# A change to a kernel

A Trainium2 kernel in raw Bass. Each change is traced through the code before it is run; then its result is given, and at the end why.

## The inputs

From the reference program:

~~~python
D_MODEL = 1024
BATCH = 1
SEQ = 512
DEPTH = 1
GRID_W = 64
CTX_LEN = 256
N_ADA = 6
DIFF_HEADS = 8
DIFF_DH = 64
Q_W = 2 * DIFF_HEADS * DIFF_DH
K_W = 2 * DIFF_HEADS * DIFF_DH
V_W = DIFF_HEADS * 2 * DIFF_DH
ATTN_OUT = V_W
Q_BLK = 128
ROPE_BASE = 10000.0
SGU_CHUNK = 128
SGU_GROUPS = 8
SGU_W = 1024
SGU_GROUP_W = SGU_W // SGU_GROUPS
Z_W = 2 * SGU_W
GATE_W = 2 * D_MODEL
IN_W = Q_W + K_W + V_W + Z_W + GATE_W
PEER_HEADS = 8
PEER_N_KEYS = 128
PEER_N_EXPERTS = PEER_N_KEYS * PEER_N_KEYS
PEER_TOPK = 16
PEER_PK_DIM = 128
PEER_Q_DIM = 2 * PEER_PK_DIM
PEER_BLK = 128
RMS_EPS = 1e-6
DEPTH_2 = 2
N_MIXERS = 2
RWKV_HEAD = 64
RWKV_HEADS = D_MODEL // RWKV_HEAD
DECAY_LORA = 64
AAA_LORA = 64
MV_LORA = 32
GATE_LORA = 160
GN_EPS = 64e-5
N_RWKV_BRANCHES = 6
ATT_HEADS = 16
QK_HEAD = 64
V_HEAD = 64
Q_LORA = 256
KV_LORA = 128
IDX_HEADS = 8
IDX_DIM = 64
TOPK_MAX = 256
Q_BLOCK = 128
DSA_IN = Q_LORA + KV_LORA + IDX_DIM + IDX_HEADS
REL_BUCKETS = 32
REL_MAX_DIST = 128
def setup_inputs(seed=0):
    out = dict(first_inputs(seed))
    for name, value in second_inputs(seed + 1).items():
        if name != "x":
            out[name + "_2"] = value
    return out
def setup_inputs(seed=0):
    import zlib
    import numpy as np
    out = dict(_drawn_inputs(seed))
    spreads = {}
    factors = {'g_pre_mix': 4.968,
     'g_post_mix': 6.045,
     'g_post_ffn': 8.0,
     'b_gate': 8.0,
     'lambda_q1': 4.087,
     'lambda_q2': 8.0,
     'lambda_k2': 3.921,
     'subln_g': 7.364,
     'sgu_ln_g': 7.849,
     'sgu_ln_b': 7.892,
     'sgu_b': 7.763,
     'rwkv_w1_2': 5.348,
     'rwkv_w2_2': 5.242,
     'rwkv_a0_2': 5.475,
     'rwkv_k_k_2': 8.0,
     'rwkv_k_a_2': 5.014,
     'rwkv_lnx_g_2': 8.0,
     'rwkv_lnx_b_2': 8.0,
     'dsa_q_norm_g_2': 8.0,
     'dsa_kv_norm_g_2': 8.0,
     'dsa_kidx_g_2': 8.0,
     'dsa_kidx_b_2': 8.0,
     'ffn_conv_b_2': 5.959}
    for name, (base, spread) in spreads.items():
        noise = np.random.default_rng([zlib.crc32(name.encode()), seed]).standard_normal(out[name].shape)
        drawn = base * np.exp(spread * noise) if base else spread * noise
        out[name] = __import__('jax').numpy.asarray(drawn.astype(out[name].dtype))
    for name, factor in factors.items():
        out[name] = (out[name] * factor).astype(out[name].dtype)
    return out
~~~

## The kernel

This version passes the check below. Parts that the changes do not touch are left out, as marked.

~~~python
from contextlib import ExitStack, contextmanager
import numpy as np
import concourse.bass as bass
from concourse import mybir
F32 = mybir.dt.float32
F32R = mybir.dt.float32r
U32 = mybir.dt.uint32
ALU = mybir.AluOpType
ACT = mybir.ActivationFunctionType
AX = mybir.AxisListType
P = 128
D = 1024
T = 512
CTX = 256
KD = D // P
TT = T // P
W = 512
HEADS = 16
DH = 64
LK = T + CTX
# ... lines 21 to 57 left out
    return pool.tensor_tensor(out, out, mhalf, ALU.pow)
def over_partitions(row):
    return row.to_broadcast([P, row.shape[1]])
def product3(pe, out, left, right, start, stop):
# ... lines 62 to 67 stand in the diff
def split_lo(dve, split, i, acc, hi_done, copied):
    cols = slice(i * P, (i + 1) * P)
    dve.wait_ge(hi_done, i + 1)
    dve.tensor_tensor(split[1][:, :, cols], acc[:, i % 2], split[0][:, :, cols].bitcast(F32), ALU.subtract).then_inc(copied, 1)
def diff_attention(nc, d, split, kept, kept_loaded):
    VH = 8
    KT = LK // P
    SCALE = DH ** -0.5
    N = VH * TT
    with phase(nc, "small_loaded", "turned", "turn_copied",
# ... lines 78 to 85 left out
        q, k, ident = kept
# ... lines 87 to 98 left out
        st = sb("at_st", [P, N, 4])
        rs = sb("at_rs", [P, 2, N])
# ... lines 101 to 113 left out
        with nc.Block() as block:
# ... lines 115 to 120 left out
            def _(pool):
                steps = Steps(pool, pool_steps)
                steps(pool.memset(mhalf[:], -0.5))
                for i in range(TT):
                    pool.wait_ge(squared, N - TT + i + 1)
                    root_reciprocal(pool, steps, ss[:, i], ss[:, i], 1e-6, mhalf[:]).then_inc(rooted, 1)
            @block.tensor
            def _(pe):
                pe.wait_ge(keys_kept, 32)
                for n, (what, i) in enumerate(order):
# ... lines 131 to 135 left out
                    for c in range(KD):
                        mm = pe.transpose(tr[n % 2][:, c * P:(c + 1) * P], rows[:, c * P:(c + 1) * P], ident[:])
# ... lines 138 to 140 left out
                for n in range(N + 3):
                    if n < N:
# ... lines 143 to 151 left out
                    if 2 <= n <= N + 1:
# ... lines 153 to 156 left out
                        for c in range(KT):
                            mm = pe.transpose(tr[0][:, c * P:(c + 1) * P], a[:, m % 2, c * P:(c + 1) * P], ident[:])
# ... lines 159 to 171 left out
                pe.wait_ge(o_copied, N)
                for i in range(TT):
# ... lines 174 to 176 left out
                    for c in range(KD):
                        mm = pe.transpose(tr[i % 2][:, c * P:(c + 1) * P], o[:, i, c * P:(c + 1) * P], ident[:])
                    mm.then_inc(o_turned, 1)
            @block.scalar
            def _(act):
# ... lines 182 to 193 left out
                for n in range(N + 2):
                    if n < N:
# ... lines 196 to 209 left out
                for m in range(N - 4, N):
# ... lines 211 to 216 left out
            def _(dve):
# ... lines 218 to 249 left out
                for n in range(N):
# ... lines 251 to 262 left out
                combine(N - 1)
                for m in range(N - 4, N):
                    copy_o(m)
                dve.wait_ge(o_copied, N)
# ... lines 267 to 275 left out
def input_products(nc, d, kept, kept_loaded):
    RING, NB, G = 8, 16, 8
# ... lines 278 to 282 left out
    before = [sum(tiles[:b]) for b in range(NB + 1)]
# ... lines 284 to 289 left out
    with phase(nc, "r0_loaded", "r1_loaded", "r2_loaded", "r3_loaded", "r4_loaded", "r5_loaded", "r6_loaded", "r7_loaded",
               "s0_stored", "s1_stored", "s2_stored", "s3_stored", "s4_stored", "s5_stored", "s6_stored", "s7_stored",
               "small_loaded", "w_hi", "w_lo", "slice_used", "unit_done", "gelu_done", "averaged", "rooted", "v_done", "mixed",
# ... lines 293 to 300 left out
            small_loaded, w_hi, w_lo, slice_used, unit_done, gelu_done, averaged, rooted, v_done, mixed,
# ... lines 302 to 316 left out
        with ExitStack() as own:
            early, _ = tensors(nc, own)
            rows = early("ip_rows", [P, XT, D])
            xT = early("ip_xT", [P, KD, LK])
# ... lines 321 to 326 left out
        wh = sb("ip_wh", [P, RING, W], F32R)
# ... lines 328 to 338 left out
        ident = sb("ip_ident", [P, P])
# ... lines 340 to 353 left out
        acc = ps("ip_acc", [P, 8, W])
# ... lines 355 to 370 left out
        def free(eng, m):
            m -= 8
            if 0 <= m < bank_at[4]:
                eng.wait_ge(gelu_done, m + 1)
# ... lines 375 to 396 left out
        with nc.Block() as block:
            @block.sync
            def _(sp):
# ... lines 400 to 429 left out
                sp.dma_start(ident[:], d["ident"]).then_inc(c_loaded, 16)
# ... lines 431 to 439 left out
                for b in range(NB + 2):
                    for k in range(KD):
# ... lines 442 to 448 left out
                        if n == NB * KD - 1:
# ... lines 450 to 452 left out
                            sp.dma_start(kept[2][:], d["ident"]).then_inc(kept_loaded[0], 16)
# ... lines 454 to 466 left out
            def _(pe):
                def product(b):
                    xh, xl = s if b >= 14 else h
# ... lines 470 to 547 left out
            def _(act):
                def hi(n):
# ... lines 550 to 552 left out
                    act.activation(wh[:, n % RING], raw[:, n % RING], ACT.Copy).then_inc(w_hi, 1)
# ... lines 554 to 588 left out
                for b in range(NB):
# ... lines 590 to 592 left out
                    if b < 4:
                        for t in range(TT):
                            act.wait_ge(unit_done, before[b] + t + 1)
                            at = (D if b < 2 else 0) + b % 2 * W
                            act.activation(z[:, t, at:at + W], bank(bank_at[b] + t), ACT.Gelu).then_inc(gelu_done, 1)
# ... lines 598 to 628 left out
            def _(dve):
# ... lines 630 to 660 left out
                def add_mod(first, last):
                    dve.wait_ge(mod_turned, last // 4)
                    step(dve.tensor_tensor(vec[:, first:last], acc[:, 7, 2 * first:2 * last].rearrange("p (n u) -> p n u", u=2),
# ... lines 664 to 669 left out
                def lower_h(u, k):
                    at = xT[:, k, side(u)]
# ... lines 672 to 675 left out
                for m in range(AB):
                    dve.wait_ge(mod_summed, m + 1)
                    dve.tensor_copy(modr[:, m], acc[0:2, 4 + m % 2, :]).then_inc(mod_out, 1)
                    if m < 3:
                        for n in (2 * m, 2 * m + 1):
                            i = row_order[n]
                            dve.wait_ge(row_turned, n + 1)
                            dve.tensor_copy(xT[:, :, i * P:(i + 1) * P], row_turn(n)).then_inc(row_out, 1)
# ... lines 684 to 702 left out
                for i in range(TT):
                    v = z[:, i, D:2 * D]
                    dve.wait_ge(gelu_done, TT + i + 1)
# ... lines 706 to 719 left out
                for g in range(G):
                    at = slice(g * P, (g + 1) * P)
                    dve.wait_ge(mixed, g + 1)
                    dve.wait_ge(gelu_done, 4 * TT)
# ... lines 724 to 743 left out
def mix_and_query(nc, d, x, keys_in, keys_loaded):
    CR, QB = 16, 4
    with phase(nc, "a0_loaded", "a1_loaded", "a2_loaded", "a3_loaded", "o0_loaded", "o1_loaded", "c0_loaded", "c1_loaded", "c2_loaded",
               "c3_loaded", "a_hi", "a_lo", "o_hi", "o_lo", "c_hi", "c_lo", "gates_loaded", "x0_loaded", "x1_loaded", "x2_loaded",
               "vec_loaded", "a_done", "o_done", "c_used", "c_done", "combined", "rows_ready", "turned", "hi_done", "lo_done",
               "summed", "rooted", "y_read", "x_done", "x0_stored", "x1_stored", "x2_stored", "x3_stored", "out_ready", "q0_stored", "q1_stored", "q2_stored", "q3_stored",
# ... lines 750 to 753 left out
            summed, rooted, y_read, x_done, x0_stored, x1_stored, x2_stored, x3_stored, out_ready, q0_stored, q1_stored, q2_stored, q3_stored,
            row_kept, pool_steps, dve_steps), ExitStack() as ctx:
        sb, ps = tensors(nc, ctx)
        xh, xl = x
        xr = sb("mq_x", [P, D])
        rows = sb("mq_rows", [P, 2, D])
        gt = sb("mq_gt", [P, D])
# ... lines 761 to 765 left out
        ident = sb("mq_ident", [P, P])
# ... lines 767 to 783 left out
        acc = ps("mq_acc", [P, 8, W])
# ... lines 785 to 795 left out
        def pair(n):
            at = n % 4 * 2
            return acc[:, at:at + 2, :]
        def turn(n):
            return pair(n).rearrange("p b w -> p (b w)").rearrange("p (k t) -> p k t", k=KD)
        def query_bank(b, t):
            first = C[b] + (2 if b == 0 else 1) * (t // 2)
            return acc[:, first % 4 * 2 + t % 2, :]
# ... lines 804 to 809 left out
        with nc.Block() as block:
            @block.sync
            def _(sp):
# ... lines 813 to 835 left out
                def store_q(n):
                    b, t = divmod(n, TT)
                    sp.wait_ge(out_ready, n + 1)
# ... lines 839 to 895 left out
            def _(pe):
                def wide(n, i, k, hi, lo, done):
                    for half in range(2):
                        at = slice(half * W, (half + 1) * W)
                        mm = product3(pe, pair(n)[:, half, :], (xh[:, k, tok(i)], xl[:, k, tok(i)]),
# ... lines 901 to 911 left out
                def turn_rows(n, j):
                    pe.wait_ge(rows_ready, j + 1)
                    for k in range(KD):
                        mm = pe.transpose(turn(n)[:, k, :], rows[:, j % 2, k * P:(k + 1) * P], ident[:])
                    mm.then_inc(turned, 1)
                def query(b, t):
                    pe.wait_ge(lo_done, TT + t + 1)
                    for k in range(KD):
                        n = b * KD + k
                        pe.wait_ge(c_lo, n + 1)
                        mm = product3(pe, query_bank(b, t), (xh[:, k, tok(t)], xl[:, k, tok(t)]),
                                      (ch[:, n % CR], cl[:, n % CR]), k == 0, k == KD - 1)
                        if k == KD - 1:
# ... lines 925 to 930 stand in the diff
                    wide(A[1], 1, k, ah, al, a_done)
                branch(2)
                pe.wait_ge(vec_loaded, 96)
                turn_rows(T1[0], 0)
                turn_rows(T1[1], 1)
# ... lines 936 to 962 left out
                for b in range(1, QB):
                    for t in range(TT):
                        n = b * TT + t
                        if b == 1:
                            if t < 2:
                                pe.wait_ge(out_ready, t + 1)
                            else:
                                pe.wait_ge(lo_done, TT + 3)
                        elif b == 2:
                            if t < 2:
                                pe.wait_ge(out_ready, 2 + t + 1)
                            else:
                                pe.wait_ge(lo_done, TT + 4)
# ... lines 976 to 981 stand in the diff
                    act.wait_ge(a_loaded[k % 4], 16 * (k // 4 + 1))
                    act.activation(ah[:, k], araw[:, k % 4], ACT.Copy).then_inc(a_hi, 1)
                def o_split(k):
                    act.wait_ge(o_loaded[k % 2], 16 * (k // 2 + 1))
# ... lines 986 to 997 left out
                def copy_hi(n, i, j):
                    act.wait_ge(turned, j + 1)
                    act.activation(xh[:, :, tok(i)], turn(n), ACT.Copy).then_inc(hi_done, 1)
# ... lines 1001 to 1010 left out
                def copy_q(n):
# ... lines 1012 to 1018 left out
                    act.activation(stage[:, n % 4], query_bank(b, t), ACT.Copy).then_inc(out_ready, 1)
                act.dma_start(ident[:], d["ident"]).then_inc(vec_loaded, 16)
                act.dma_start(gt[:], vec(2)).then_inc(vec_loaded, 16)
# ... lines 1022 to 1101 left out
            def _(dve):
# ... lines 1103 to 1113 left out
                def copy_lo(n, i, j):
                    dve.wait_ge(hi_done, j + 1)
                    dve.tensor_tensor(xl[:, :, tok(i)], turn(n), xh[:, :, tok(i)].bitcast(F32), ALU.subtract).then_inc(lo_done, 1)
                def join(i):
# ... lines 1118 to 1122 left out
                    dve.scalar_tensor_tensor(halves(r), pair(O[i]), st[:, i, 1:2], halves(gt[:]), ALU.mult,
# ... lines 1124 to 1135 left out
                step(dve.tensor_tensor(gt[:], gt[:], rows[:, 0], ALU.mult), wait=False)
# ... lines 1137 to 1155 left out
NK = 128
HK = PH * TK
# ... lines 1158 to 1163 left out
GT = 8
# ... lines 1165 to 1172 left out
    sb, _ = tensors(nc, ctx)
# ... lines 1174 to 1180 left out
def expert_scores(nc, d, x, ut, ut_loaded, total, picked, weight, n_loaded, keyed, first):
# ... lines 1182 to 1193 left out
    with phase(nc, "u0_loaded", "u1_loaded", "u2_loaded", "u3_loaded", "u_hi", "u_lo", "h_done", "gelu_done",
# ... lines 1195 to 1200 left out
            u0_loaded, u1_loaded, u2_loaded, u3_loaded, u_hi, u_lo, h_done, gelu_done,
# ... lines 1202 to 1207 left out
        xh, xl = x
        hb = ps("ex_hb", [P, 2, T])
# ... lines 1210 to 1233 left out
        with ExitStack() as own:
# ... lines 1235 to 1238 left out
            acc = ps("eg_acc", [P, 2, 2, GT // 2, NK])
# ... lines 1240 to 1246 left out
        ident = sb("ec_ident", [P, P])
# ... lines 1248 to 1258 left out
        with nc.Block() as block:
            @block.sync
            def _(sp):
# ... lines 1262 to 1269 left out
                def store(at, n):
                    sp.wait_ge(gelu_done, at + 1)
# ... lines 1272 to 1303 left out
            def _(pe):
                def scores_of(at, n):
                    pe.wait_ge(u_lo, at + 1)
                    if n >= 2:
                        pe.wait_ge(gelu_done, at - 1)
                    for k in range(KD):
                        mm = product3(pe, hb[:, n % 2, 0:ND], (uh[:, n % SLOTS, k, :], ul[:, n % SLOTS, k, :]),
                                      (xh[:, k, P:T], xl[:, k, P:T]), k == 0, k == KD - 1)
                    mm.then_inc(h_done, 1)
                def turn_half(i, g):
# ... lines 1314 to 1317 left out
                    for k in range(KD):
                        mm = pe.transpose(turn[:, k, :], q[:, i % 2, g * KD + k, :], ident[:])
# ... lines 1320 to 1327 left out
                def gates_of(group, n):
# ... lines 1329 to 1331 left out
                    for h in range(2):
                        pe.wait_ge(copied, group * 2 + h + 1)
                        for t in range(GT // 2):
                            mm = pe.matmul(acc[:, u, h, t, :], b[:, r, h * (GT // 2) + t, :],
# ... lines 1336 to 1341 stand in the diff
                        pe.wait_ge(small_loaded, 48)
                        turn_half(0, 0)
                        turn_half(0, 1)
                    if n == 1:
# ... lines 1346 to 1351 left out
                    if n == CHOICE - 1:
                        pe.wait_ge(sel_ready, TT)
                        pe.wait_ge(scores_copied, 2 * TT)
                        for c in range(3):
                            for i in range(1, TT):
                                mm = pe.transpose(sc[:, 4 * c + i - 1, :], chosen[:, i, c, :], ident[:])
                            mm.then_inc(sel_turned, 1)
                with pe.Fori(0, LOOPS) as i:
                    for m in range(BODY):
                        scores_of(i * BODY + (CHOICE + m), CHOICE + m)
# ... lines 1362 to 1367 stand in the diff
                    act.wait_ge(u_loaded[n % SLOTS], at * (16 // SLOTS) + (16 - n % SLOTS * (16 // SLOTS)))
                    if n >= SLOTS:
                        act.wait_ge(h_done, at - (SLOTS - 1))
                    act.activation(uh[:, n % SLOTS], ut[:, n % SLOTS], ACT.Copy).then_inc(u_hi, 1)
                def gelu(at, n):
# ... lines 1373 to 1375 left out
                    act.activation(ge[:, n % SLOTS, :], hb[:, n % 2, 0:ND], ACT.Gelu).then_inc(gelu_done, 1)
# ... lines 1377 to 1403 left out
                def copy_gates(i, m):
# ... lines 1405 to 1408 left out
                    for h in range(2):
                        act.wait_ge(bank_done, group * 2 + (h + 1 + 2 * GR))
                        first = m % 4 * GT + h * (GT // 2)
                        act.activation(rows[:, first:first + GT // 2, :], acc[:, m % 2, h], ACT.Copy).then_inc(copied, 1)
# ... lines 1413 to 1425 left out
                act.dma_start(ident[:], d["ident"]).then_inc(small_loaded, 16)
# ... lines 1427 to 1512 left out
            def _(dve):
# ... lines 1514 to 1535 left out
                def dots_of(count):
                    nonlocal dotted
                    for n in range(dotted, min(dotted + count, HK)):
                        dot(n)
                    dotted = min(dotted + count, HK)
# ... lines 1541 to 1561 left out
                def finish(i):
# ... lines 1563 to 1565 left out
                    to = chosen[:, i, 2, :] if i else weight[:]
# ... lines 1567 to 1647 left out
                dve.tensor_tensor(weight[:], weight[:], dots[:], ALU.mult)
def expert_sums(nc, d, total, picked, weight, n_loaded, keyed, ready, next_in, next_loaded, rows_stored):
    BODY = 2 * GI
    RING = 4
    HALVES = D // W
    OB = (TT - 1) * HALVES
    with phase(nc, "e0_loaded", "e1_loaded", "v0_loaded", "v1_loaded", "v_hi", "v_lo", "gated", "act_hi", "act_lo", "key_done",
# ... lines 1655 to 1660 left out
        vt, ge, gk = keyed
# ... lines 1662 to 1668 left out
        gt = sb("jn_gate", [P, D])
        gp = sb("jn_gp", [P, D])
        ident = sb("jn_ident", [P, P])
# ... lines 1672 to 1674 left out
        xT, low, mix, x0 = next_in
        ob = ps("es_ob", [P, OB, W])
        acc = ps("jn_acc", [P, KD, P])
# ... lines 1678 to 1682 left out
        def bank(i):
            if i % 2 == 0:
                return acc[:]
            return ob[:, i - 1:i + 1, :].rearrange("p u (k t) -> p (u k) t", t=P)
        e_loaded, v_loaded = (e0_loaded, e1_loaded), (v0_loaded, v1_loaded)
        with nc.Block() as block:
            @block.sync
            def _(sp):
                def load(first, u):
                    load_keys(sp, d, (vt, ge, gk), first, u, (e_loaded[u], e_loaded[u], v_loaded[u]))
                load(GI, 1)
                sp.wait_ge(ready[0], 32)
                sp.sem_inc(e_loaded[0], 32)
                sp.wait_ge(ready[1], 16)
# ... lines 1697 to 1703 left out
                sp.dma_start(gt[:], over_partitions(d["mod"][:, 5 * D:6 * D])).then_inc(vec_loaded, 16)
                sp.dma_start(ident[:], d["ident"]).then_inc(vec_loaded, 16)
# ... lines 1706 to 1714 left out
            def _(pe):
                def body(at, first, count):
                    for m in range(count):
# ... lines 1718 to 1725 left out
                        mm.then_inc(key_done, 1)
                def turn(i):
                    for u in range(2):
                        pe.wait_ge(rows_done, 2 * i + u + 1)
# ... lines 1730 to 1735 stand in the diff
                body(NK - BODY, False, BODY - RING)
                for t in range(TT - 1):
                    for m in range(BODY - RING, BODY):
                        if t == 0:
# ... lines 1740 to 1755 left out
            def _(act):
                def body(at, loads, first):
                    for m in range(BODY):
# ... lines 1759 to 1763 left out
                        act.activation(vh[:, r], vt[:, m // GI, m % GI], ACT.Copy).then_inc(v_hi, 1)
# ... lines 1765 to 1777 left out
                def copy_out(i, count):
                    for u in range(count):
                        ks = slice(u * KD // 2, (u + 1) * KD // 2)
                        act.wait_ge(turned, 2 * i + u + 1)
                        act.activation(xT[:, ks, i * P:(i + 1) * P], bank(i)[:, ks], ACT.Copy).then_inc(copied, 1)
# ... lines 1783 to 1802 left out
            def _(dve):
                def body(at, loads, first):
                    for m in range(BODY):
# ... lines 1806 to 1814 left out
                        dve.tensor_tensor(vl[:, r], vt[:, u, c], vh[:, r].bitcast(F32), ALU.subtract).then_inc(v_lo, 1)
# ... lines 1816 to 1819 left out
                        dve.scalar_tensor_tensor(total[:, 0, :], near[:, r], weight[:, bass.ds(at + m, 1)], total[:, 0, :],
# ... lines 1821 to 1827 left out
                step(dve.tensor_tensor(gt[:], gt[:], gp[:], ALU.mult))
                for i in range(TT):
                    dve.wait_ge(rooted, i + 1)
                    dve.wait_ge(row_loaded[i], 16)
                    for u in range(2):
                        cols = slice(u * W, (u + 1) * W)
                        step(dve.scalar_tensor_tensor(y_row(i)[:, cols], y_row(i)[:, cols], st[:, i, 1:2], gt[:, cols], ALU.mult,
# ... lines 1835 to 1838 left out
                dve.tensor_copy(xT[:, half, T - P:T], bank(TT - 1)[:, half]).then_inc(copied, 1)
# ... lines 1840 to 1843 left out
        sb, _ = tensors(nc, own)
# ... lines 1845 to 1855 left out
def projected_ffn(nc, d, x, w, n, x_in, x_out, first, onward=None, onward_loaded=None, bias_stored=None):
# ... lines 1857 to 1861 left out
    RING = 4
# ... lines 1863 to 1866 left out
    with phase(nc, "p0_loaded", "p1_loaded", "p2_loaded", "p3_loaded", "p_hi", "p_lo", "rows_loaded", "vec_loaded", "tile_done",
# ... lines 1868 to 1870 left out
               "averaged2", "rooted2", "x2_done", "turned2", "copied2", "win_loaded", "in_done", "in_copied",
# ... lines 1872 to 1876 left out
            win_loaded, in_done, in_copied, summed3, rooted3, latent_done, turned3, turn_copied3, bias_loaded, bias_done, bias_copied, bias_out, out_stored), ExitStack() as ctx:
        sb, ps = tensors(nc, ctx)
        xh, xl = x
# ... lines 1880 to 1882 left out
        ident = sb("pf_ident", [P, P])
# ... lines 1884 to 1891 left out
        wh = sb("pf_wh", [P, 2, 2, D], F32R)
# ... lines 1893 to 1899 left out
        if onward:
# ... lines 1901 to 1911 left out
            with ExitStack() as own:
                sb, _ = tensors(nc, own)
                hold = sb("pf_hold", [P, (6 + C) * T])
                xT = sb("pf_xT", [P, KD, T])
                win = sb("pf_win", [P, KD, DSA_IN])
        acc = ps("pf_acc", [P, 2 * TT, W])
        ring = raw[:].rearrange("p u s n -> p (u s) n")
        up = acc[:, 0:4].rearrange("p (u s) t -> p u s t", u=2)
        order = [b for half in (1, 0) for b in range(half * 4, half * 4 + 4)]
        w_loaded = (w0_loaded, w1_loaded)
        def slot(b):
            if b % 4 < 2:
                return wh[:, b % 4], wl[:, b % 4]
            at = slice(b % 2 * (KD // 2), (b % 2 + 1) * (KD // 2))
            return tuple(t[:, at, :].rearrange("p k t -> p (k t)").rearrange("p (s n) -> p s n", s=2) for t in (xh, xl))
# ... lines 1927 to 1929 left out
        def sums(i):
            return acc[:, 2 * i:2 * i + 2, :]
        def turn(i):
            return acc[:, 2 * i:2 * i + 2, :].rearrange("p b w -> p (b w)").rearrange("p (k t) -> p k t", k=KD)
# ... lines 1934 to 1937 left out
        with nc.Block() as block:
            @block.sync
            def _(sp):
                sp.dma_start(ident[:], d["ident"]).then_inc(vec_loaded, 16)
# ... lines 1942 to 1967 left out
                if onward:
# ... lines 1969 to 1972 left out
                    sp.dma_start(win[:], d["dsa_w_in"].rearrange("(k p) n -> p k n", p=P)).then_inc(win_loaded, 16)
# ... lines 1974 to 1987 left out
            def _(pe):
                def project(i, k):
                    for s in range(2):
                        mm = product3(pe, acc[:, 2 * i + s, :], (xh[:, k, tok(i)], xl[:, k, tok(i)]),
# ... lines 1992 to 1994 left out
                def turn_rows(i, ready, done):
                    pe.wait_ge(ready, i + 1)
                    for k in range(KD):
                        mm = pe.transpose(turn(i)[:, k, :], xr[:, i, k * P:(k + 1) * P], ident[:])
# ... lines 1999 to 2013 left out
                def first_up(u, s, tokens):
                    for k in range(KD):
                        at = slice(k * P, (k + 1) * P)
                        mm = product3(pe, up[:, u, s, tokens], (wh[:, u, s, at], wl[:, u, s, at]),
                                      (xh[:, k, tokens], xl[:, k, tokens]), k == 0, k == KD - 1)
                    return mm
                pe.wait_ge(lo_done, TT - 1)
                for u in range(2):
                    pe.wait_ge(w_lo, u + 1)
# ... lines 2023 to 2028 stand in the diff
                        first_up(u, s, slice(T - P, T)).then_inc(up_done, 1)
                with pe.Fori(1, C // 2) as i:
                    for u in range(2):
                        pe.wait_ge(w_lo, i * 2 + u + 1)
                        for s in range(2):
                            pe.wait_ge(conv_done, i * 4 + 2 * u + s + 1)
                            for k in range(KD):
                                at = slice(k * P, (k + 1) * P)
                                mm = product3(pe, up[:, u, s, :], (wh[:, u, s, at], wl[:, u, s, at]),
                                              (xh[:, k, :], xl[:, k, :]), k == 0, k == KD - 1)
                            mm.then_inc(up_done, 1)
                def down(c, b):
                    i, s = divmod(b, 2)
                    hi, lo = slot(c // 2)
                    return product3(pe, acc[:, b, :], (hh[:, c, tok(i)], hl[:, c, tok(i)]),
# ... lines 2044 to 2063 left out
                def inward(i):
                    pe.wait_ge(copied2, i + 1)
                    for k in range(KD):
                        mm = pe.matmul(acc[:, 2 * i, 0:DSA_IN], xT[:, k, tok(i)], win[:, k, :], start=(k == 0), stop=(k == KD - 1))
                    mm.then_inc(in_done, 1)
                def turn_latent(i):
                    pe.wait_ge(latent_done, i + 1)
                    pe.wait_ge(bias_copied, 2)
                    for c, rows in enumerate((hrow[:, i, 0:P], hrow[:, i, P:QL], hrow[:, i, QL:QL + KL],
                                              ki2[:, i].rearrange("p a b -> p (a b)"))):
                        mm = pe.transpose(acc[:, 2 * i + 1, c * P:(c + 1) * P], rows, ident[:])
                    mm.then_inc(turned3, 1)
                if onward:
                    pe.wait_ge(copied2, 2)
                    pe.wait_ge(bias_loaded, 32)
                    pe.matmul(acc[0:AH, 1, :], rb, hot[:, 0:W], start=True, stop=True).then_inc(bias_done, 1)
                    pe.matmul(acc[0:AH, 3, 0:BIAS - W], rb, hot[:, W:BIAS], start=True, stop=True).then_inc(bias_done, 1)
                    pe.wait_ge(win_loaded, 32)
                    inward(0)
                    inward(1)
                    turn_rows(TT - 1, x2_done, turned2)
                    inward(2)
# ... lines 2086 to 2091 stand in the diff
                def split(count, u):
                    act.wait_ge(w_loaded[u], count * 32)
                    act.activation(wh[:, u], raw[:, u], ACT.Copy).then_inc(w_hi, 1)
                def copy_hi(i):
                    act.wait_ge(turned, i + 1)
                    act.activation(xh[:, :, tok(i)], turn(i), ACT.Copy).then_inc(hi_done, 1)
# ... lines 2098 to 2129 left out
                def copy_turned(i):
                    act.wait_ge(turned2, i + 1)
                    act.activation(xT[:, :, tok(i)], turn(i), ACT.Copy).then_inc(copied2, 1)
                def copy_in(i):
                    act.wait_ge(in_done, i + 1)
                    act.activation(hrow[:, i, :], acc[:, 2 * i, 0:DSA_IN], ACT.Copy).then_inc(in_copied, 1)
                if onward:
# ... lines 2137 to 2140 left out
                    act.activation(fb[:, 0:W], acc[0:AH, 1, :], ACT.Copy, scale=-1.0).then_inc(bias_copied, 1)
                    act.activation(fb[:, W:BIAS], acc[0:AH, 3, 0:BIAS - W], ACT.Copy, scale=-1.0).then_inc(bias_copied, 1)
# ... lines 2143 to 2146 left out
                    for i in range(TT):
                        act.wait_ge(turned3, i + 1)
                        act.activation(lat[:, :, tok(i)], acc[:, 2 * i + 1, 0:3 * P].rearrange("p (c t) -> p c t", c=3),
                                       ACT.Copy)
                        act.activation(kiT[:, tok(i)], acc[:, 2 * i + 1, 3 * P:4 * P], ACT.Copy).then_inc(turn_copied3, 1)
            @block.gpsimd
            def _(pool):
                steps = Steps(pool, pool_steps)
                def split(b, u):
                    pool.wait_ge(w_hi, b + 1)
                    pool.tensor_tensor(wl[:, u], raw[:, u], wh[:, u].bitcast(F32), ALU.subtract).then_inc(w_lo, 1)
                def root(j, i, ready, done):
                    pool.wait_ge(ready, i + 1)
# ... lines 2160 to 2180 left out
            def _(dve):
# ... lines 2182 to 2194 left out
                def copy_lo(i):
                    dve.wait_ge(hi_done, i + 1)
                    dve.tensor_tensor(xl[:, :, tok(i)], turn(i), xh[:, :, tok(i)].bitcast(F32), ALU.subtract).then_inc(lo_done, 1)
# ... lines 2198 to 2240 left out
                if onward:
                    dve.wait_ge(win_loaded, 32)
                    for i in range(TT):
                        dve.wait_ge(in_copied, i + 1)
# ... lines 2245 to 2262 left out
RC = 64
NC_ = T // RC
LOG_DECAY = -float(np.exp(-0.5))
def rwkv_inputs(nc, d, given, low_loaded, rows_stored, carried, gates, stored, slot_loaded, masks_loaded):
# ... lines 2267 to 2269 left out
    with phase(nc, "small_loaded", "w0_loaded", "w1_loaded", "mixed", "low_done", "low_ready",
               "bank_done", "copied", "decay_step", "squared", "summed", "rooted", "nrm_used", "rk_done", "rk_summed", "out_ready",
               "slot_used", "mix_steps", "dve_steps", "unit_steps", "parts_done", "bonus_done", "bonus_steps") as (
            small_loaded, w0_loaded, w1_loaded, mixed, low_done, low_ready, bank_done, copied,
            decay_step, squared, summed, rooted, nrm_used, rk_done, rk_summed, out_ready, slot_used, mix_steps, dve_steps, unit_steps, parts_done, bonus_done, bonus_steps), ExitStack() as ctx:
        sb, ps = tensors(nc, ctx)
        x, low, mix, _ = given
# ... lines 2277 to 2292 left out
        acc = ps("ri_acc", [P, 6, T])
# ... lines 2294 to 2297 left out
        with nc.Block() as block:
            @block.sync
            def _(sp):
# ... lines 2301 to 2311 left out
                def store(i, u):
                    n = i * 2 + u
                    sp.wait_ge(out_ready, n + 1)
# ... lines 2315 to 2329 left out
                for to, name in zip(masks, ("mask2", "lmask", "emask", "eye2", "ident", "mean64", "centre64")):
# ... lines 2331 to 2344 left out
            def _(pe):
# ... lines 2346 to 2361 left out
                with pe.Fori(0, KD // 2) as i:
                    for u in range(2):
                        n = i * 2 + u
                        pe.wait_ge(w_loaded[u], i * (16 * LOADS) + 16 * LOADS)
                        for j, what in enumerate(ORDER):
                            pe.wait_ge(copied, i * 12 + (6 * u + j + 1))
                            if what < 3:
                                for k in range(KD):
# ... lines 2370 to 2373 left out
                                    mm = pe.matmul(acc[:, j, :], wt[:, u, what, k, :], xm[:, what, k, :], start=(k == 0),
# ... lines 2375 to 2420 left out
            def _(dve):
# ... lines 2422 to 2448 left out
                with dve.Fori(0, KD // 2) as i:
                    for u in range(2):
# ... lines 2451 to 2461 left out
                        def ready(what):
# ... lines 2463 to 2501 left out
            def _(pool):
                def gated(n, q, u):
# ... lines 2504 to 2508 left out
                    pool.tensor_tensor(gate[:, u], gate[:, u], norm[:, 0, q].to_broadcast([P, T]), ALU.mult).then_inc(out_ready, 1)
# ... lines 2510 to 2514 left out
def rwkv_chunks(nc, d, gt, hs, carried, gates, stored, slot_loaded, masks_loaded, r_all, y_all):
    LEVELS = 5
    SLOTS = 4
    with phase(nc, "slot2_loaded", "slot3_loaded", "ba_done", "ba_masked",
# ... lines 2519 to 2527 left out
        _, ar01, bk01, vT01, mask2, lmask, emask, eye, ident, _, _ = carried
# ... lines 2529 to 2573 left out
        with nc.Block() as block:
# ... lines 2575 to 2759 left out
            def _(dve):
# ... lines 2761 to 2800 left out
                def state_maps(n):
                    dve.wait_ge(rg_done, n + 1)
                    dve.tensor_tensor(gt[:, n].rearrange("p (i e) t -> p e i t", e=2), out(n % 2, 2, 1),
# ... lines 2804 to 2903 left out
def rwkv_scan(nc, d, gt, hs, pc, consts, r, y, split, first):
    HQ = KD // 2
    CEN = 2
    with phase(nc, "late_loaded", "y_done", "y_added", "s_done", "s_ready", "centred", "squared", "var_done", "rooted",
               "inverted", "spread", "divided", "gated", "out_ready", "hi_done", "lo_done", "copied", "cleared", "first_hi", "first_lo") as (
            late_loaded, y_done, y_added, s_done, s_ready, centred, squared, var_done, rooted, inverted, spread,
            divided, gated, out_ready, hi_done, lo_done, copied, cleared, first_hi, first_lo), ExitStack() as ctx:
        sb, ps = tensors(nc, ctx)
        s = sb("rs_s", [P, KD, RC])
        eye, mean, cen = consts
# ... lines 2914 to 2919 left out
        sp_ = ps("rs_sp", [P, 2, W])
# ... lines 2921 to 2929 left out
        def state(half):
            return sp_[:, half, 0:HQ * RC].rearrange("p (q t) -> p q t", q=HQ)
        raw, ph, pl, first_loaded, _ = first
        ring = raw[:].rearrange("p u s n -> p (u s) n")
        with nc.Block() as block:
# ... lines 2935 to 2942 left out
            def _(pe):
                def next_state(e):
                    for half in range(2):
                        pe.wait_ge(s_ready, 2 * (e - 1) + half + 1)
                        for q in range(HQ):
                            for h in heads:
                                pe.matmul(state(half)[h, q], hs[h, half * HQ + q, e, :], eye[h, :], start=True, stop=False)
                            for h in heads:
                                mm = pe.matmul(state(half)[h, q], gt[h, half * HQ + q, e, :], s[h, half * HQ + q, :],
# ... lines 2952 to 2960 left out
                for e in range(1, NC_ + 3):
# ... lines 2962 to 2972 left out
                    if m < NC_:
# ... lines 2974 to 2977 left out
                        pe.matmul(yc[:, m % CEN], cen[:], of(y, m), start=True, stop=True).then_inc(centred, 1)
# ... lines 2979 to 2987 left out
                    if b >= 0:
                        pe.wait_ge(inverted, b + 1)
                        if b:
                            pe.wait_ge(divided, b)
                        for q in range(KD):
                            for c, h in enumerate(heads):
# ... lines 2994 to 2999 stand in the diff
                act.dma_start(gate[:], d["vg"][1].rearrange("(q p) t -> p q t", p=P)).then_inc(late_loaded, 16)
                act.wait_ge(cleared, 1)
                for e in range(1, NC_ + 5):
                    o = e - 5
                    if o >= 0:
                        act.wait_ge(out_ready, o + 1)
# ... lines 3006 to 3023 left out
            def _(dve):
# ... lines 3025 to 3032 left out
                for e in range(1, NC_ + 5):
# ... lines 3034 to 3051 left out
                    if 0 <= o < NC_:
# ... lines 3053 to 3057 left out
                        dve.tensor_tensor(of(y, o), of(y, o), of(bonus, o), ALU.add).then_inc(out_ready, 1)
# ... lines 3059 to 3066 left out
def rwkv_recurrence(nc, d, carried, gates, stored, slot_loaded, masks_loaded, r, y, split, first):
    with ExitStack() as ctx:
        sb, _ = tensors(nc, ctx)
        gt = sb("rr_gt", [P, KD, NC_, RC])
        hs = sb("rr_hs", [P, KD, NC_, RC])
        rwkv_chunks(nc, d, gt, hs, carried, gates, stored, slot_loaded, masks_loaded, r, y)
        rwkv_scan(nc, d, gt, hs, carried[0], (carried[7], carried[9], carried[10]), r, y, split, first)
AH = 16
IH = 8
QL, KL = 256, 128
DSA_IN = QL + KL + 64 + IH
# ... lines 3078 to 3085 left out
        lat, kiT, wi, _, (wuq, wqi, wuk, wuv) = onward
# ... lines 3087 to 3120 left out
def sparse_attention(nc, d, o, split, bias_stored, first):
    N = AH * TT
    SL = 4
# ... lines 3124 to 3131 left out
    with phase(nc, "bias_loaded", "ident_loaded", "index_done", "relu_done", "scored", "cleared", "causal", "chosen", "masked",
               "bias_ready", "s_done", "logits_done", "exp_done", "p_turned", "p_copied", "o_done", "o_scaled", "o_turned",
               "hi_done", "o_out", "dve_steps") as (
            bias_loaded, ident_loaded, index_done, relu_done, scored, cleared, causal, chosen, masked,
            bias_ready, s_done, logits_done, exp_done, p_turned, p_copied, o_done, o_scaled, o_turned,
# ... lines 3137 to 3142 left out
        ident = sb("sa_ident", [P, P])
# ... lines 3144 to 3146 left out
        eT = sb("sa_eT", [P, SL, T])
        st = sb("sa_st", [P, N, 2])
        rs = sb("sa_rs", [P, N])
        rows = sb("sa_rows", [P, TT, D])
        sp_ = ps("sa_sp", [P, 4, T])
        tp = ps("sa_tp", [P, 2, T])
        op = ps("sa_op", [P, 2, T])
        rp = sp_[:].rearrange("p u t -> p (u t)").rearrange("p (u k t) -> p u k t", u=2, k=KD)
        with nc.Block() as block:
            @block.sync
            def _(sp):
                sp.dma_start(ident[:], d["ident"]).then_inc(ident_loaded, 16)
# ... lines 3159 to 3165 left out
            def _(pool):
# ... lines 3167 to 3178 left out
                for n in range(N):
# ... lines 3180 to 3187 left out
            def _(pe):
                for n, (i, h) in enumerate(index):
# ... lines 3190 to 3192 left out
                    pe.matmul(sp_[:, n % 4, 0:keys], o["qiT"][at, h // 2, i * P:(i + 1) * P], o["kiT"][at, 0:keys],
# ... lines 3194 to 3196 left out
                for n in range(N + PV):
                    for j in ((n, n + 1) if n < N and n % 2 == 0 else ()):
# ... lines 3199 to 3202 left out
                        pe.matmul(sp_[:, j % 4, 0:width(j)], o["qT"][at, h // 2, i * P:(i + 1) * P],
                                  o["kT"][at, h // 2, 0:width(j)], start=True, stop=True).then_inc(s_done, 1)
                    if TURN <= n < N + TURN:
                        m = n - TURN
                        pe.wait_ge(exp_done, m + 1)
                        if m >= 2:
                            pe.wait_ge(p_copied, m - 1)
                        for c in range(m // AH + 1):
                            mm = pe.transpose(tp[:, m % 2, c * P:(c + 1) * P], e[:, m % SL, c * P:(c + 1) * P], ident[:])
                        mm.then_inc(p_turned, 1)
                    if n >= PV:
                        m = n - PV
                        h, i = job(m)
                        pe.wait_ge(p_copied, m + 1)
                        if m >= 2:
                            pe.wait_ge(o_scaled, m - 1)
                        for c in range(i + 1):
                            mm = pe.matmul(op[:, m % 2, 0:64], eT[:, m % SL, c * P:(c + 1) * P],
                                           o["v"][:, c, h * 64:(h + 1) * 64], start=(c == 0), stop=(c == i))
                        mm.then_inc(o_done, 1)
                pe.wait_ge(o_scaled, N)
                for i in range(TT):
                    if i >= 2:
                        pe.wait_ge(o_out, i - 1)
# ... lines 3227 to 3232 stand in the diff
                for n, (i, h) in enumerate(index):
                    keys = (i + 1) * P
                    dve.wait_ge(relu_done, n + 1)
                    if h == 0:
                        ins = dve.tensor_scalar(sc[:, i, 0:keys], r[:, n % 2, 0:keys], o["wi"][:, i, h:h + 1], None, ALU.mult)
# ... lines 3238 to 3254 left out
                def logits(n):
# ... lines 3256 to 3259 left out
                    dve.tensor_tensor_reduce(lg[:, n % SL, 0:width(n)], sp_[:, n % 4, 0:width(n)], bm[:, n % 2, 0:width(n)], 1.0,
# ... lines 3261 to 3267 left out
                for n in range(0, N, 2):
# ... lines 3269 to 3283 left out
                for m in range(N - PV - 1, N):
# ... lines 3285 to 3288 left out
            def _(act):
                for n, (i, h) in enumerate(index):
# ... lines 3291 to 3294 left out
                    act.activation(r[:, n % 2, 0:keys], sp_[:, n % 4, 0:keys], ACT.Relu).then_inc(relu_done, 1)
                for n in range(N + TURN):
                    if n >= TURN:
# ... lines 3298 to 3301 left out
                        act.activation(eT[:, m % SL, 0:width(m)], tp[:, m % 2, 0:width(m)], ACT.Copy).then_inc(p_copied, 1)
                    if n < N:
# ... lines 3304 to 3313 left out
        sb, _ = tensors(nc, ctx)
# ... lines 3315 to 3319 left out
def whole_block(nc, d):
    outer = ExitStack()
    with ExitStack() as ctx:
# ... lines 3323 to 3339 left out
        sb, _ = tensors(nc, ctx)
        total, picked, weight = sb("wb_po", [P, TT, D]), sb("wb_picked", [P, HK], U32), sb("wb_weight", [P, HK])
# ... lines 3342 to 3345 left out
        expert_scores(nc, d, x, keys_in, keys_loaded, total, picked, weight, gather_semaphores(nc, ctx, "u", NR), keyed, first)
        expert_sums(nc, d, total, picked, weight, gather_semaphores(nc, ctx, "v", TT), keyed, first, given, given_loaded, rows_stored)
# ... lines 3348 to 3351 left out
        sb, _ = tensors(nc, own)
# ... lines 3353 to 3397 left out
def constants():
    f = np.float32
    c = {"ident": np.eye(P, dtype=f), "iota": np.tile(np.arange(P, dtype=f), (P, 1))}
# ... lines 3401 to 3410 left out
    c["centre64"] = c["ident"] - c["mean64"]
# ... lines 3412 to 3469 left out
~~~

## The check

Each version is built for the chip and then run in the instruction-level simulator with its race detector on. The run must end, and the outputs must be finite and agree with the reference within bounds. A version can fail by a data race, a semaphore race, a deadlock, NaN or inf, wrong values, a read of memory that it has not written, or a refusal by the build. The simulator fills memory that was never written with NaN and refuses most reads of bytes that still belong to an earlier tile.

## Change 1, to the kernel above

~~~diff
--- before.py
+++ after.py
@@ -62,6 +62,9 @@
     pe.matmul(out, left[0], right[0], start=start, stop=False)
     pe.matmul(out, left[0], right[1], start=False, stop=False)
     return pe.matmul(out, left[1], right[0], start=False, stop=stop)
+def keep_busy(pe, out, left, right, count):
+    for _ in range(count):
+        pe.matmul(out, left, right, start=True, stop=True)
 def split_pair(nc, ctx, name, tokens=T):
     sb, _ = tensors(nc, ctx)
     return tuple(sb(f"{name}_{part}", [P, KD, tokens], F32R) for part in ("hi", "lo"))
@@ -925,6 +928,7 @@
                             mm.then_inc(c_done, 1)
                         elif t == TT - 1:
                             mm.then_inc(c_used, 1)
+                keep_busy(pe, acc[:, 7, :], xh[:, 0, 0:P], xh[:, 0, :], 15)
                 for k in range(KD):
                     pe.wait_ge(a_lo, k + 1)
                     wide(A[0], 0, k, ah, al, a_done)
@@ -976,6 +980,8 @@
                         else:
                             pe.wait_ge(out_ready, TT + t + 1)
                         query(b, t)
+                pe.wait_ge(out_ready, 2 * TT + 1)
+                keep_busy(pe, acc[:, 0, :], xh[:, 0, 0:P], xh[:, 0, :], 14)
             @block.scalar
             def _(act):
                 def a_split(k):
@@ -1336,6 +1342,7 @@
                                            a[:, r, h * (GT // 2) + t, :], start=True, stop=True)
                         mm.then_inc(bank_done, 1)
                 pe.sem_inc(bank_done, 2 * GR)
+                keep_busy(pe, hb[:, 1, :], xh[:, 0, 0:P], xh[:, 0, :], 9)
                 for n in range(CHOICE):
                     scores_of(n, n)
                     if n == 0:
@@ -1362,6 +1369,8 @@
                         gates_of(i * BODY + m, m)
                 for n in range(TAIL, NK):
                     scores_of(n, n)
+                pe.wait_ge(gelu_done, NK - 1)
+                keep_busy(pe, hb[:, 0, :], xh[:, 0, 0:P], xh[:, 0, :], 16)
             @block.scalar
             def _(act):
                 def split_u(at, n):
@@ -1730,6 +1739,7 @@
                         for k in range(u * KD // 2, (u + 1) * KD // 2):
                             mm = pe.transpose(bank(i)[:, k], x_row(i)[:, k * P:(k + 1) * P], ident[:])
                         mm.then_inc(turned, 1)
+                keep_busy(pe, acc[:, 0, :], weight[:], weight[:], 14)
                 body(0, True, BODY)
                 with pe.Fori(1, NK // BODY - 1) as i:
                     body(i * BODY, False, BODY)
@@ -2023,6 +2033,7 @@
                     for s in range(2):
                         first_up(u, s, slice(0, T - P))
                 turn_rows(3, x_done, turned)
+                keep_busy(pe, acc[:, 4, 0:T - P], wh[:, 0, 0, 0:P], xh[:, 0, 0:T - P], 12)
                 pe.wait_ge(lo_done, TT)
                 for u in range(2):
                     for s in range(2):
@@ -2086,6 +2097,9 @@
                     turn_latent(0)
                     inward(3)
                     for i in range(1, TT):
+                        if i == TT - 1:
+                            pe.wait_ge(in_copied, 1)
+                            keep_busy(pe, acc[:, 0, :], win[:, 0, 0:P], xT[:, 0, :], 4)
                         turn_latent(i)
             @block.scalar
             def _(act):
@@ -2994,6 +3008,7 @@
                                 mm = pe.matmul(ip[h, q, :], dev[:, b % 2, q, c:c + 1].to_broadcast([RC, RC]), eye[0:RC, :],
                                                start=True, stop=True)
                         mm.then_inc(spread, 1)
+                keep_busy(pe, sp_[:, 0, 0:W // 2], cen[:], gt[:, 0, 0:4, :].rearrange("p c t -> p (c t)"), 5)
             @block.scalar
             def _(act):
                 act.dma_start(bonus[:], d["bonus"].rearrange("(q p) t -> p q t", p=P)).then_inc(late_loaded, 16)
@@ -3227,6 +3242,8 @@
                     for c in range(KD):
                         mm = pe.transpose(rp[:, i % 2, c, :], rows[:, i, c * P:(c + 1) * P], ident[:])
                     mm.then_inc(o_turned, 1)
+                pe.wait_ge(p_copied, N)
+                keep_busy(pe, tp[:, 0, :], ident[:], eT[:, 0, :], 6)
             @block.vector
             def _(dve):
                 step = Steps(dve, dve_steps)
~~~

### Trace

1. Hunks in order.
 - Helper `keep_busy`: `count` matmuls, each `start=True, stop=True`, no increment.
 - `mix_and_query` start: 15 into `acc[:, 7, :]`, from `xh[:, 0, 0:P]` and `xh[:, 0, :]`.
 - `mix_and_query` end: wait `out_ready` 9, then 14 into `acc[:, 0, :]`.
 - `expert_scores` start: 9 into `hb[:, 1, :]`. End: wait `gelu_done` 127, then 16 into `hb[:, 0, :]`.
 - `expert_sums` start: 14 into `acc[:, 0, :]` from `weight`.
 - `projected_ffn`: 12 into `acc[:, 4, 0:384]`; and, under `onward`, wait `in_copied` 1, then 4 into `acc[:, 0, :]` from `win` and `xT`.
 - `rwkv_scan` end: 5 into `sp_[:, 0, 0:256]` from `cen` and `gt`, no wait.
 - `sparse_attention` end: wait `p_copied` 64, then 6 into `tp[:, 0, :]` from `ident` and `eT[:, 0, :]`.

2. Legality. Outputs are PSUM, 512, 384, 256 or 128 fp32 columns, each within one 2 KiB bank. Operands are SBUF, 128 partitions, stationary 128 columns. `xh` and `wh` are both F32R; `weight`, `win`/`xT`, `cen`/`gt` and `ident`/`eT` pair plain tiles the kernel already feeds to the PE or the vector engine. `HK` = 8·16 = 128, so `weight[:]` is [128, 128] and matches `acc[:, 0, :]`. No tile is added, so no space grows.

3. `mix_and_query` start. Is `xh` complete, and is bank 7 idle? The next line is `wide(A[0], 0, k, ah, al, a_done)`, which reads `xh` after only `a_lo`, a weight-split count; thus attention rows are complete at phase entry. The in-phase writer is `copy_hi`, after `turned`, whose increment follows these matmuls on the PE; the Trainium skill states that matmuls start and complete in program order. Bank 7 belongs to pair 3, not yet filled by anything, and its next group opens with `start`.

4. `mix_and_query` end. Which query last held bank 0? The list `C` is left out, but the printed waits fix it up to rotation. `b == 1, t < 2` waits for copies 1 and 2, so C[1] ≡ C[0] mod 4. `b == 2, t < 2` waits for 3 and 4, the pair C[0]+2. `b == 3` waits for `TT + t + 1`, so it reuses query 1's banks. Counting four A, four O, four T1 and two T2 pairs before C[0] gives 14, so C[0] mod 4 = 2. Then b = 3 fills pairs 2 and 3, b = 2 fills pairs 0 and 1, and `query_bank(2, 0)` is bank 0, n = 8.
 `out_ready` at 2·4 + 1 = 9 is exactly copy n = 8. That the numbering has no gap is inferred; the chosen constant agrees with it. Copies still running read banks 1 to 7 only. ACT counts `out_ready` on to 16 without needing the PE tail, so the wait ends.

5. `expert_scores`. First `scores_of(0)` writes `hb[:, 0]` and `scores_of(1)` writes `hb[:, 1]`; the nine matmuls precede both, and gelu of n = 1 waits for an `h_done` issued later. At the tail n = 126 is bank 0 and n = 127 is bank 1. `scores_of` requires `gelu_done >= at - 1` to reuse the slot of n - 2, so index m done means m + 1; 127 covers n = 126. Gelu of 127 reads the other bank.
 Could `xh[:, 0, 0:P]` be unwritten, as scores use only `P:T`? `query(b, 0)` read `tok(0)` in the previous phase, after `lo_done` 5, so it holds data. An alias inside the omitted lines cannot be excluded from print, but no printed line writes it.

6. `expert_sums`. `weight` is finished by `dve.tensor_tensor(weight[:], weight[:], dots[:], ALU.mult)`, last in the previous block, with no increment. Does the PE read race with it? It crosses the block boundary, the ordering step 3's `xh` reads also rely on. The first reader of `acc` waits for `turned`, incremented after `turn(0)`, later in PE order. `ob` takes 3·2 = 6 banks, `acc` two others, so clearing written bits there leaves `ob` sums alone.

7. `projected_ffn`, bank 4. Previous holder: `turn(2)`, banks 4 and 5, read by `copy_hi(2)` on ACT and `copy_lo(2)` on DVE. `pe.wait_ge(lo_done, TT - 1)` = 3 lies above, and `copy_lo(2)` waits for `hi_done` 3, so both readers are finished. `turn(3)` being read now occupies banks 6 and 7; `first_up` uses 0 to 3. `xh[:, 0, 0:384]` excludes the `tok(3)` that `copy_hi(3)` is writing. `wh[:, 0]` is ready by `w_lo` 1; its last use, `first_up(u, s, slice(T - P, T))`, is still ahead, so a refill keyed to `up_done` cannot yet have begun.

8. `onward`. Inserted at i = 3, after `inward(3)`, which waited for `copied2` 4, so all of `xT` is present; `win_loaded` 32 was awaited. Bank 0 last held `inward(0)`; `copy_in(0)` increments `in_copied`. `turn_latent(0)` has already passed `latent_done` 1, made by DVE after `in_copied` 1, so the wait is already met. Later `turn_latent(3)` writes bank 7. A refill of `win` after `in_done` 4 would lie in lines left out; none is printed.

9. `rwkv_scan`, the only tail with no wait. Does anything still read `sp_` bank 0? `state(half)` covers columns 0:256 there. States feed y, y feeds `centred`, then the variance, then `inverted`; the PE's last spread waited for `inverted` 8. The last needed state was therefore copied long before. The outstanding reader after the last `spread` is the divide over `ip`, a [.., 8, 64] region of 512 columns, one bank of its own size; where it sits is left out, but nothing printed puts it in `sp_`. `gt[:, 0]` was written by `state_maps(0)`, whose view `p (i e) t` spans all eight chunks, so 0:4 is filled. The slice [128, 4, 64] flattens to 256.

10. `sparse_attention`. PV steps already waited for `p_copied` m + 1 to 64, so `tp` is idle. Slot 0 of `eT`: m = 48 to 60 by fours has i = 3, width 512, so every column is written. `ident` was used just before. `rp` lies in `sp_`, other banks.

11. Trailing matmuls carry no increment. Do they leak past the block? The last `weight` product in `expert_scores` carries none either and is consumed in the next phase, so the boundary orders completed engine work. No result of a dummy product is read.

12. Weighing: every bank has a released holder and every operand a prior writer. The riskiest access is `sp_[:, 0, 0:W // 2]` without a wait, closed by `pe.wait_ge(inverted, b + 1)` at b = 7; next is bank 0 at `out_ready` 9. A pass is expected, with residual risk in omitted aliases.

Verdict before the run: it passes the check (chance of passing: 88 in 100).

### Result

The version passed the check. It also gave the right result on a Trainium2 chip.

## Why change 1 passed

A near version failed with a data race:

~~~text
RaceCondition: Single-core race (core 0)
WRITE(es_v_7512) without proper synchronization with prior op READ(es_v_7512) which is PE instruction #6980, but this WRITE is only synchronized with PE instructions through #6975. The current op is SDMA packets on HWDGE queue of SP (qSPDynamicHW) engines 0,1,2,3,4,5,6,7,8,9,10,11,12,13,14,15 (#580 on engine 0).
Prior Instruction I-14382 :  PE Matmult out=[dt.float32@jn_acc_14296_set:[[1024, 128], [1, 512]]] in=[dt.float32@es_v_7512_set:[[8192, 128], [1, 512]], dt.float32@es_v_7512_set:[[8192, 128], [1, 128]]] start_tensor_calc=True stop_tensor_calc=True tile_size=(128, 128) tile_position=(0, 0) 
[cut]
~~~

From that version to this one:

~~~diff
--- before.py
+++ after.py
@@ -1740,6 +1740,5 @@
                             mm = pe.transpose(bank(i)[:, k], x_row(i)[:, k * P:(k + 1) * P], ident[:])
                         mm.then_inc(turned, 1)
-                pe.wait_ge(ready[1], 16)
-                keep_busy(pe, acc[:, 0:KD // 2].rearrange("p k t -> p (k t)"), vt[:, 0, 0, 0:P], vt[:, 0, 0, 0:W], 5)
+                keep_busy(pe, acc[:, 0, :], weight[:], weight[:], 14)
                 body(0, True, BODY)
                 with pe.Fori(1, NK // BODY - 1) as i:
~~~

The easiest place to break is the warm-up in `expert_sums`. Its dummy matmuls increment no semaphore, so no later writer of an operand can wait for them directly. The operand must therefore be one that nothing rewrites while they may run.

The line that keeps this right is `keep_busy(pe, acc[:, 0, :], weight[:], weight[:], 14)`. The phase's key loads are `load_keys(sp, d, (vt, ge, gk), first, u, ...)`, and `weight` is not among their destinations. The printed body only reads it, as `weight[:, bass.ds(at + m, 1)]` on the vector engine. It is written by `dve.tensor_tensor(weight[:], weight[:], dots[:], ALU.mult)` in the preceding block.

The near version read `vt[:, 0, 0, ...]` instead. Its `pe.wait_ge(ready[1], 16)` ordered the read after the load, but not the reload after the read. The message names that pair: an SP-queue DMA writing `es_v_7512` against PE #6980, with the write ordered only through PE #6975. The gap of five fits the five dummies. The printed consumers of `vt` are the ACT copy to `vh` and the DVE subtraction; the wait before the reload is left out, but by the message it does not cover the dummies.

The deciding rule, from the code and the message, is that a DMA refill of a buffer must be ordered after every compute instruction that reads it. The output is safe because `turn(0)` follows on the PE, where the Trainium skill says matmuls complete in program order.

The trace in hindsight. Step 6 decided it in part: it showed that `weight` is written before the read and that `acc` is free, but never asked who rewrites the operand while the dummies may run, which is the hazard the near version met. Step 7 asked that question for `wh`, step 8 for `win`. The recounts hold: 6 + 2 banks, `out_ready` 9, `gelu_done` 127, `p_copied` 64. Step 4 rested on a guessed order of pairs, step 8 on unseen `win` refills, step 9 on the unseen place of `ip`, and step 5 on unseen aliases. The pass settles these doubts for the checker, and the correct chip run found no harm.

To carry over. When dummy matmuls without an increment are added, check for each operand not only who writes it before but which DMA or engine rewrites it next, and whether that writer's wait covers the new PE read. A ring slot refilled on other engines' counts that do not cover the new PE read is unsafe to borrow.
